# A change to a kernel

A Trainium2 kernel in raw Bass. Each change is traced through the code before it is run; then its result is given, and at the end why.

## The inputs

From the reference program:

~~~python
D_MODEL = 1024
BATCH = 1
SEQ = 1024
DEPTH = 1
HEAD_A = 64
N_HEADS_A = 8
C_A = N_HEADS_A * HEAD_A
R_DECAY = 64
R_ICLR = 64
R_VRES = 32
GN_EPS = HEAD_A * 1e-5
C_B = 512
CONV_W = 3
C_C = 512
POOL_WINDOWS = (2, 4, 8, 16)
N_POOL_GROUPS = 4
G_C = C_C // N_POOL_GROUPS
N_BRANCH = 3
BRANCH_W = 512
NORM_EPS = 1e-6
N_RWKV_IN = 4 * C_A + R_DECAY + R_ICLR
N_CONV_IN = 4 * C_B
N_POOL_IN = 2 * C_C
N_GATE_IN = N_BRANCH * D_MODEL
N_IN = N_RWKV_IN + N_CONV_IN + N_POOL_IN + N_GATE_IN
N_META = 16
CHUNK = 64
META_PAD = (-N_META) % CHUNK
N_FGROUPS = 4
FGROUP_DIM = 128
F_WIDTH = N_FGROUPS * FGROUP_DIM
N_HEADS = 8
HEAD_DK = 128
HEAD_DV = 128
QK_WIDTH = N_HEADS * HEAD_DK
V_WIDTH = N_HEADS * HEAD_DV
QKV_WIDTH = 2 * QK_WIDTH + V_WIDTH
CONV_K = 5
SPLIT_SIZES = (F_WIDTH, QKV_WIDTH, V_WIDTH, 4 * N_HEADS, D_MODEL, D_MODEL)
IN_WIDTH = sum(SPLIT_SIZES)
N_GROUPS = 8
EXPERTS_PER_GROUP = 8
N_EXPERTS = N_GROUPS * EXPERTS_PER_GROUP
TOP_K = 2
D_EXPERT = 256
def setup_inputs(seed=0):
    out = dict(first_inputs(seed))
    for name, value in second_inputs(seed + 1).items():
        if name != "x":
            out[name + "_2"] = value
    return out
def setup_inputs(seed=0):
    import zlib
    import numpy as np
    out = dict(_drawn_inputs(seed))
    spreads = {}
    factors = {'rwkv_w_up': 8.0,
     'rwkv_a0': 3.107,
     'rwkv_gn_b': 4.422,
     'a_log_bwd_2': 2.744,
     'out_norm_g_2': 3.628,
     'b_router_group_2': 17.89,
     'b_router_expert_2': 23.167}
    for name, (base, spread) in spreads.items():
        noise = np.random.default_rng([zlib.crc32(name.encode()), seed]).standard_normal(out[name].shape)
        drawn = base * np.exp(spread * noise) if base else spread * noise
        out[name] = jnp.asarray(drawn.astype(out[name].dtype))
    for name, factor in factors.items():
        out[name] = (out[name] * factor).astype(out[name].dtype)
    return out
~~~

## The kernel

This version passes the check below. Parts that the changes do not touch are left out, as marked.

~~~python
from contextlib import ExitStack, nullcontext
import numpy as np
import concourse.bass as bass
from concourse import mybir
F32 = mybir.dt.float32
I32 = mybir.dt.int32
F32R = mybir.dt.float32r
ALU = mybir.AluOpType
ACT = mybir.ActivationFunctionType
AX = mybir.AxisListType
ds = bass.ds
P = 128
D = 1024
KT = D // P
EPS = 1e-6
SEQ = 1024
N_META = 16
LEN = SEQ + N_META
C_BR = 512
CT = C_BR // P
N_RWKV_IN = 4 * C_BR + 128
N_CONV_IN = 4 * C_BR
N_POOL_IN = 2 * C_BR
N_IN = N_RWKV_IN + N_CONV_IN + N_POOL_IN + 3 * D
CONV_AT = N_RWKV_IN
POOL_AT = CONV_AT + N_CONV_IN
GATE_AT = POOL_AT + N_POOL_IN
RC = 64
# ... lines 29 to 31 left out
POOL_WINDOWS = (2, 4, 8, 16)
HEADS = 8
DK = 128
F_W = 512
QKV_AT = F_W
Z_AT = QKV_AT + 3 * HEADS * DK
AB_AT = Z_AT + HEADS * DK
GF_AT = AB_AT + 4 * HEADS
IN2 = GF_AT + 2 * D
# ... lines 41 to 47 stand in the diff
D_EXP = 256
BT = 64
N_BLK = (2 * LEN + N_EXP * (BT - 1)) // BT
TURN = 6
N_BLK += -N_BLK % TURN
N_SLOT = N_BLK * BT
MAX_BLK = -(-LEN // BT)
VACANT = 1 << 20
N_LOG = N_GRP + N_EXP
# ... lines 57 to 62 left out
class Steps:
    def __init__(self, eng, sem, base=0):
        self.eng, self.sem, self.base, self.n = eng, sem, base, 0
    def then(self, instruction):
        instruction.then_inc(self.sem, 1)
        self.n += 1
        self.eng.wait_ge(self.sem, self.base + self.n)
class Plan:
    def __init__(self, sem, keys):
        self.sem, self.keys, self.n = sem, keys, len(keys)
# ... lines 73 to 75 left out
    def begin(self, eng):
        eng.sem_inc(self.sem, 1)
    def wait_turn(self, eng, turn):
        eng.wait_ge(self.sem, turn * self.n + 1)
    def step(self, instruction, *key):
        assert self.keys[self.done % self.n] == key, (self.keys[self.done % self.n], key)
        self.done += 1
        instruction.then_inc(self.sem, 1)
    def wait(self, eng, turn, *key):
        eng.wait_ge(self.sem, turn * self.n + self.value[key])
# ... lines 86 to 94 left out
class Stage:
    def __init__(self, nc, ctx, name):
        self.nc, self.ctx, self.name, self.taken = nc, ctx, name, []
        ctx.callback(self.give_back)
    def give_back(self):
        self.nc.clear_and_free_semaphores(self.taken)
        self.nc.all_engine_barrier()
    def sb(self, name, shape, dt=F32):
        return self.ctx.enter_context(self.nc.sbuf_tensor(f"{self.name}_{name}_sb", shape, dt))
    def ps(self, name, shape, dt=F32):
        return self.ctx.enter_context(self.nc.psum_tensor(f"{self.name}_{name}_ps", shape, dt))
    def sem(self, name):
        self.taken.append(self.nc.alloc_semaphore(name=f"{self.name}_{name}"))
        return self.taken[-1]
    def sems(self, name, n=2):
        return [self.sem(f"{name}{k}") for k in range(n)]
def norm_project(nc, name, src, n_tok, rows, gain, w, first_pairs, peeled, second, dst, ident_d, rms_d, kept=None):
# ... lines 112 to 118 left out
    with ExitStack() as ctx:
        st = Stage(nc, ctx, name)
        h = st.sb("h", [P, 2, KT, rows])
        h_hi, h_lo = kept or [st.sb(n, [P, KT, n_tok], F32R) for n in ("h_hi", "h_lo")]
        ident = st.sb("ident", [P, P])
# ... lines 124 to 135 left out
        bank = st.ps("bank", [P, 8, 512])
# ... lines 137 to 150 left out
        stored = st.sems("tile_stored")
        block = ctx.enter_context(nc.Block())
# ... lines 153 to 172 left out
        def _(act):
# ... lines 174 to 178 left out
            with act.Fori(0, n_tiles // 2) as i:
                for s in range(2):
# ... lines 181 to 185 left out
                    act.activation(xn[:rows, s, :], x_in[:rows, s, :], ACT.Copy,
                                   scale=rstd[:rows, s:s + 1]).then_inc(xn_rdy, 1)
# ... lines 188 to 238 left out
        def _(pool):
            pool.wait_ge(consts, 48)
            with pool.Fori(0, n_tiles // 2) as i:
                for s in range(2):
                    pool.wait_ge(ssq_rdy, 2 * i + s + 1)
                    pool.tensor_tensor(ms[:rows, s:s + 1], ssq[:rows, s:s + 1], rms_cols[:rows, 0:1], ALU.add).then_inc(ms_rdy, 1)
                    pool.wait_ge(ms_rdy, 2 * i + s + 1)
                    pool.tensor_tensor(rstd[:rows, s:s + 1], ms[:rows, s:s + 1], rms_cols[:rows, 1:2],
                                       ALU.pow).then_inc(rstd_rdy, 1)
# ... lines 248 to 278 left out
class ProjectBeside:
# ... lines 280 to 289 left out
        self.bank = st.ps("tile_bank", [P, 2, len(self.pcs), 512])
# ... lines 291 to 295 left out
        self.stored = st.sems("tile_stored")
# ... lines 297 to 327 left out
    def store(self, act, i, u):
        s = u % 2
        act.wait_ge(self.mm_done, i * self.per + u + 3)
        act.wait_ge(self.stored[s], i * (8 * self.per) + 16 * (u // 2 + 1))
        for n, (a, m) in enumerate(self.pcs):
            last = act.activation(self.o_sb[:, s, a:a + m], self.bank[:, s, n, 0:m], ACT.Copy)
        last.then_inc(self.evac, 1)
        act.wait_ge(self.evac, i * self.per + u + 3)
        act.dma_start(self.dst[self.column_of(i, u), :], self.o_sb[:, s, :]).then_inc(self.stored[s], 16)
# ... lines 337 to 339 left out
def conv_branch(nc, pT, conv_w, ybT, project):
    with ExitStack() as ctx:
        st = Stage(nc, ctx, "conv")
        tiles = ProjectBeside(st, *project)
        W = conv_w.shape[1]
# ... lines 345 to 351 left out
        ld = st.sem("loaded")
        tp = st.sem("taps_loaded")
        silu = st.sem("silu_ready")
        step = st.sem("dve_step")
        out_rdy = st.sem("out_ready")
        stored = st.sem("stored")
        block = ctx.enter_context(nc.Block())
        src = pT[CONV_AT:CONV_AT + N_CONV_IN, :].rearrange("(q r) t -> r q t", q=4)
        @block.sync
        def _(sp):
            with sp.Fori(0, CT) as j:
                for u in range(2):
                    tiles.load(sp, j, u)
                sp.wait_ge(out_rdy, j + 1)
                sp.dma_start(inp[:, :, :], src[ds(j * P, P), :, :]).then_inc(ld, 16)
                sp.dma_start(taps_j[:, :], conv_w[ds(j * P, P), :]).then_inc(tp, 16)
                for u in range(2, tiles.per):
                    tiles.load(sp, j, u)
        @block.tensor
        def _(pe):
            tiles.begin_product(pe)
            with pe.Fori(0, CT) as j:
                for u in range(tiles.per):
                    tiles.product(pe, j, u)
# ... lines 376 to 417 left out
        st = Stage(nc, ctx, "pool")
        tiles = ProjectBeside(st, *project)
        G = len(POOL_WINDOWS)
# ... lines 421 to 424 left out
        scale = st.sb("scale", [P, G])
        inv = st.sb("inv_cnt", [P, G, SEQ])
        sums = st.sb("sums", [P, 2, pad + SEQ])
# ... lines 428 to 430 left out
        ps = st.ps("mixed", [P, 2, 2, 512])
        ld = st.sem("loaded")
        step = st.sem("dve_step")
# ... lines 434 to 437 left out
        stored = st.sem("stored")
        block = ctx.enter_context(nc.Block())
# ... lines 440 to 460 left out
        def _(act):
            tiles.begin_store(act)
            act.wait_ge(ld, 16 * n_ld)
            for g in range(G):
                act.activation(sz[:, g, :], z[:, g, :], ACT.Silu).then_inc(silu, 1)
            for g in range(G):
                for n in range(tiles.per):
                    tiles.store(act, g, n)
            tiles.end_store(act, G)
# ... lines 470 to 498 left out
        def _(pe):
            tiles.begin_product(pe)
            for g in range(G):
                for n in range(tiles.per):
                    tiles.product(pe, g, n)
                pe.wait_ge(ld, 16 * n_ld)
                pe.wait_ge(pooled_rdy, g + 1)
                if g >= 2:
                    pe.wait_ge(out_rdy, g - 1)
                for h in range(2):
                    last = pe.matmul(ps[:, g % 2, h, :], w[:, g, :], pooled[:, g, h * 512:(h + 1) * 512], start=True, stop=True)
                last.then_inc(mixed, 1)
# ... lines 511 to 513 left out
        st = Stage(nc, ctx, "prep")
        tiles = ProjectBeside(st, *project)
        N = SEQ
# ... lines 517 to 521 left out
        par = st.sb("params", [P, 9])
# ... lines 523 to 525 left out
        cmask = st.sb("chunk_mask", [P, N])
# ... lines 527 to 537 left out
        tmp = st.sb("tmp", [P, N])
# ... lines 539 to 543 left out
        pre = st.ps("pre", [P, 2, 2, 512])
        sums = pre
        cst = st.sem("consts_loaded")
        ld = st.sem("inputs_loaded")
        step = st.sem("dve_step")
# ... lines 549 to 561 left out
        z_rdy = st.sem("silu_ready")
        stored = st.sem("stored")
        block = ctx.enter_context(nc.Block())
        src = pT[0:4 * C_BR, :].rearrange("(q r) t -> r q t", q=4)
# ... lines 566 to 705 left out
def rwkv_scan(nc, ar_d, bk_d, v_d, wc_d, masks_d, yT_d):
    NP = CT
    ROUNDS = 5
    SLOTS = 4
    with ExitStack() as ctx:
        st = Stage(nc, ctx, "scan")
# ... lines 712 to 716 left out
        S = st.sb("S", [P, 2, NP, RC])
        gb = st.sb("gb", [P, 2, NP, 2, RC])
        gk = st.sb("gk", [P, 2, NP, 2, RC])
        tok = st.sb("tok", [P, 2, NP, 3, RC])
# ... lines 721 to 726 left out
        bank = st.ps("bank", [P, 8, 512])
        GB_B, GK_B, NT_B, TOK_B, P_B, U_B, Y_B, DS_B = 0, 2, 4, (3, 4, 2), 2, 5, 6, 7
        cst = st.sem("consts_loaded")
        ld = st.sems("chunk_loaded", SLOTS)
        zero = st.sem("zeroed")
        stored = st.sems("y_stored")
# ... lines 733 to 735 left out
        dv = Plan(st.sem("dve_prepared"), [("gb",), ("gk",), ("nT",), ("p0",), ("N", 1)]
                  + [k for r in later for k in ([("N", r)] if r < ROUNDS else []) + [("P", r - 1)]] + [("P", ROUNDS)])
        ac = Plan(st.sem("act_prepared"), [("tok", m) for m in range(3)] + [("T", r) for r in range(1, ROUNDS + 1)])
# ... lines 739 to 741 left out
        block = ctx.enter_context(nc.Block())
        N_LD = 3
        bv = lambda b, n=NP: bank[:, b, 0:n * RC].rearrange("p (a t) -> p a t", t=RC)
        half = [slice(RC * x, RC * x + RC) for x in range(2)]
# ... lines 746 to 896 left out
                    dv.step(v.tensor_tensor(pp[:, s, :, :], pp[:, s, :, :], bv(P_B), ALU.add), "P", r)
# ... lines 898 to 901 left out
                        dv.step(v.tensor_copy(n_[:, r % 2, :, :], bv(0)), "N", r)
# ... lines 903 to 914 left out
                dr.step(v.tensor_tensor(S[:, 1 - s, :, :], S[:, 1 - s, :, :], wc[:, :, ds(c, 1)].broadcast_to([P, NP, RC]), ALU.mult), "S")
# ... lines 916 to 955 left out
        st = Stage(nc, ctx, "fin")
        tiles = ProjectBeside(st, *project)
        N = SEQ
# ... lines 959 to 962 left out
        par = st.sb("par", [P, 2, CT])
# ... lines 964 to 970 left out
        cst = st.sem("consts_loaded")
        ld = st.sems("loaded")
# ... lines 973 to 978 left out
        step = st.sem("dve_step")
        out_rdy = st.sem("out_ready")
        stored = st.sems("stored")
        block = ctx.enter_context(nc.Block())
        @block.sync
        def _(sp):
            sp.dma_start(blk[:, :], blockmean_d).then_inc(cst, 16)
            sp.dma_start(eps[:, :], gn_eps_d).then_inc(cst, 16)
            sp.dma_start(par[:, 0, :], gn_w).then_inc(cst, 16)
            sp.dma_start(par[:, 1, :], gn_b).then_inc(cst, 16)
            for j in range(CT):
                s, rows = j % 2, slice(j * P, (j + 1) * P)
                for u in range(tiles.per):
                    tiles.load(sp, j, u)
                if j >= 2:
                    sp.wait_ge(out_rdy, j - 1)
                for dst, src in ((y, yT_d), (bon, bonus_d), (sz, sz_d)):
                    sp.dma_start(dst[:, s, :], src[rows, :]).then_inc(ld[s], 16)
# ... lines 997 to 1057 left out
def gate_merge_out(nc, name, n_tok, rows, branches, gates, w_out, post_gain, resid_in, resid_out, neghalf_d, copy=None):
# ... lines 1059 to 1064 left out
    with ExitStack() as ctx:
        st = Stage(nc, ctx, name)
# ... lines 1067 to 1075 left out
        tmp = st.sb("tmp", [P, n_tok])
# ... lines 1077 to 1091 left out
        bank = st.ps("bank", [P, 8, 512])
# ... lines 1093 to 1110 left out
        step = st.sem("sum_step")
# ... lines 1112 to 1120 left out
        stored = st.sems("out_stored")
        copied = st.sem("copied")
        block = ctx.enter_context(nc.Block())
# ... lines 1124 to 1213 left out
        def _(pool):
            pool.wait_ge(neghalf_ld, 16)
            if post_gain is not None:
                with pool.Fori(0, n_tiles // 2) as i:
                    for s in range(2):
                        pool.wait_ge(ms_rdy, 2 * i + s + 1)
                        pool.tensor_tensor(rstd[:rows, s:s + 1], ms[:rows, s:s + 1], neghalf[:rows, :], ALU.pow).then_inc(rstd_rdy, 1)
        @block.vector
        def _(dve):
# ... lines 1223 to 1260 left out
            def stage(i, s):
                at = mT[:, :, ds(i * (2 * rows) + s * rows, rows)]
# ... lines 1263 to 1301 left out
def heads_qkv(nc, p2T, taps_d, ones_d, eps_d, qT_d, kT_d, vT_d, project):
    with ExitStack() as ctx:
        st = Stage(nc, ctx, "qkv")
        tiles = ProjectBeside(st, *project)
        N, W = LEN, taps_d.shape[1]
# ... lines 1307 to 1319 left out
        bank = st.ps("bank", [P, 2, 512])
        cst = st.sem("consts_loaded")
        ld = st.sems("head_loaded", PER)
        x_used = st.sem("x_used")
        zero = st.sem("padding_zeroed")
        stored = st.sem("stored")
        sums = [(q, c) for q in range(2) for c in range(len(pcs))]
        dv = Plan(st.sem("dve_step"), [("conv", q, k) for q in range(3) for k in range(W)] + [("out", 0), ("out", 1)])
        ac = Plan(st.sem("act_step"), [(x, q) for q in range(2) for x in ("silu", "square")] + [("ln", *w) for w in sums]
                  + [("root", 0), ("root", 1), ("silu", 2)])
        pp = Plan(st.sem("sums_step"), [("sum", *w) for w in sums])
        block = ctx.enter_context(nc.Block())
        src = p2T[QKV_AT:Z_AT, :].rearrange("(q r) t -> r q t", q=3)
        tp = taps_d.rearrange("(q r) w -> r q w", q=3)
        @block.sync
        def _(sp):
            sp.dma_start(ones[:, :], ones_d).then_inc(cst, 16)
            sp.dma_start(eps[:, :], eps_d).then_inc(cst, 16)
            with sp.Fori(0, HEADS // PER) as g:
                for u in range(PER):
                    tiles.load(sp, g, TPH * u)
                    sp.wait_ge(x_used, PER * g + u + 1)
                    sp.dma_start(x[:, u, :, pad:pad + N], src[ds(g * (PER * P) + u * P, P), :, :]).then_inc(ld[u], 16)
                    sp.dma_start(taps[:, u, :, :], tp[ds(g * (PER * P) + u * P, P), :, :]).then_inc(ld[u], 16)
                    for n in range(1, TPH):
                        tiles.load(sp, g, TPH * u + n)
        @block.vector
        def _(v):
# ... lines 1348 to 1353 left out
            with v.Fori(0, HEADS // PER) as g:
                for u in range(PER):
                    h = PER * g + u
                    for q in range(3):
# ... lines 1358 to 1360 left out
                        if q == 2:
                            ac.wait_turn(v, h)
                        for k in range(W):
                            if k:
                                dv.wait(v, h, "conv", q, k - 1)
# ... lines 1366 to 1370 left out
                    dv.wait(v, h, "conv", 2, W - 1)
                    v.sem_inc(x_used, 1)
                    for q in range(2):
                        ac.wait(v, h, "root", q)
# ... lines 1375 to 1377 left out
        def _(t):
# ... lines 1379 to 1381 left out
            with t.Fori(0, HEADS // PER) as g:
                for u in range(PER):
                    h = PER * g + u
                    for n in range(TPH):
# ... lines 1386 to 1388 left out
                        ac.wait(t, h, "square", 1)
                        for j, (q, c) in enumerate(sums):
                            if j >= 2:
                                ac.wait(t, h, "ln", *sums[j - 2])
                            else:
                                ac.wait_turn(t, h)
# ... lines 1395 to 1397 left out
        def _(a_):
# ... lines 1399 to 1402 left out
            def roots(h):
# ... lines 1404 to 1407 left out
                for q in range(2):
                    ac.wait(a_, h, "ln", q, len(pcs) - 1)
                    ac.step(a_.activation(rn[:, q, :], rn[:, q, :], ACT.Exp, scale=-0.5), "root", q)
            def silu(h, q):
                dv.wait(a_, h, "conv", q, W - 1)
# ... lines 1413 to 1415 left out
                if q < 2:
                    ac.wait(a_, h, "silu", q)
                    ac.step(a_.activation(sq[:, q, :], s[:, q, :], ACT.Square), "square", q)
            def store(h, row):
                ac.wait(a_, h, "silu", 2)
                a_.dma_start(vT_d[ds(row, P), :], s[:, 2, :]).then_inc(stored, 16)
                for q, dst in ((0, qT_d), (1, kT_d)):
                    dv.wait(a_, h, "out", q)
                    a_.dma_start(dst[ds(row, P), :], o[:, q, :]).then_inc(stored, 16)
            with a_.Fori(0, HEADS // PER) as g:
                for u in range(PER):
                    h = PER * g + u
                    silu(h, 0)
                    tiles.store(a_, g, TPH * u)
                    silu(h, 1)
                    tiles.store(a_, g, TPH * u + 1)
                    roots(h)
                    silu(h, 2)
                    store(h, g * (PER * P) + u * P)
# ... lines 1435 to 1549 stand in the diff
        tot = st.sb("tot", [HD, NCH])
        totb = st.sb("totb", [P, HD, NCH])
# ... lines 1552 to 1558 stand in the diff
        pe = st.sem("transposed")
        gc_half = st.sem("half_ready")
        tt = st.sem("tot_stored")
        tb = st.sem("tot_loaded")
# ... lines 1563 to 1571 stand in the diff
            sp.dma_start(par[:, 0:1], alog_d).then_inc(ld, 16)
            sp.dma_start(par[:, 1:2], dtb_d).then_inc(ld, 16)
# ... lines 1574 to 1579 stand in the diff
            sp.wait_ge(tt, 16)
            sp.dma_start(totb[:, :, :].rearrange("p h c -> p (h c)"),
                         tot_d.rearrange("(a h) c -> a (h c)", a=1).broadcast_to([P, HD * NCH])).then_inc(tb, 16)
            sp.wait_ge(ac, 7)
            sp.dma_start(etot_d.rearrange("(a h) c -> a (h c)", a=1), etot[0:1, :, :].rearrange("p h c -> p (h c)")).then_inc(stored, 16)
# ... lines 1585 to 1608 stand in the diff
            c.then(v.tensor_tensor(tmp[:, :, 1, :], totb[0:ROWS, :, :], tok[:, :, 0, :], ALU.subtract))
            v.tensor_scalar(tok[:, :, 2, :], tok[:, :, 1, :], -1.0, None, ALU.mult).then_inc(gc_half, 1)
            v.wait_ge(gc_half, 2)
            v.wait_ge(ac, 6)
            c.then(v.tensor_scalar(tok[:, :, 3, :], tmp[:, :, 0, :], -1.0, None, ALU.mult))
# ... lines 1614 to 1640 stand in the diff
    ROUNDS = 5
    part = (slice(0, CA), slice(CA, P))
    rows = (slice(0, CA), slice(CA, R))
    PLACES = 3 * NCH
    with ExitStack() as ctx:
        st = Stage(nc, ctx, "dlt")
        ident = st.sb("ident", [P, P])
# ... lines 1648 to 1658 left out
        et = st.sb("etot", [P, 4, 2, NCH])
# ... lines 1660 to 1669 left out
        S = st.sb("S", [P, 2, 2, P])
# ... lines 1671 to 1679 left out
        bank = st.ps("bank", [P, 8, 512])
        U_B, DS_B, O_B, NT_B, P_B, A_B = 0, 1, 2, 3, 5, 7
        cst = st.sem("consts_loaded")
        filled = st.sem("constants_filled")
        gs_ld = st.sem("decays_loaded")
        k_ld = st.sems("k_and_q_loaded", 3)
        v_ld = st.sem("v_loaded")
        z_ld = st.sem("z_loaded")
        stored = st.sem("y_stored")
        dirs, halves = range(2), range(2)
# ... lines 1690 to 1693 left out
        NF = 3
# ... lines 1695 to 1721 left out
        ab = Plan(st.sem("act_inverted"), [("n", f) for f in range(NF)] + [("NT", *w) for w in powers] + [("pt", g) for g in halves])
# ... lines 1723 to 1741 left out
        block = ctx.enter_context(nc.Block())
# ... lines 1743 to 1833 left out
        def _(t):
# ... lines 1835 to 1838 left out
            def prepare(h):
# ... lines 1840 to 1854 left out
                for i, (x, g) in enumerate(FILLS):
# ... lines 1856 to 1862 left out
                    src = (kT if x == "kk" else qT)[:, s, :]
# ... lines 1864 to 1876 left out
            def invert(h):
# ... lines 1878 to 1906 left out
                for i, (r, u) in enumerate(powers):
# ... lines 1908 to 1913 left out
                    for j, m in enumerate(mats(u)):
# ... lines 1915 to 1917 left out
                        at = (2 * j + 1 if r < ROUNDS else j) * CA
# ... lines 1919 to 2040 left out
                    vb.step(v.tensor_tensor(pc[:, m, :], pc[:, m, :], blocks(p_bank(("P", r, u)), 4), ALU.add), "P", r, u)
# ... lines 2042 to 2251 left out
def route(nc, resid2, gain_d, w_rg, b_rg, w_re, b_re, cst_d, hn_d, slot_asg, weight_d, table_d):
    with ExitStack() as ctx:
        st = Stage(nc, ctx, "rt")
        R, NT = ROWS, NCH
        half = NT // 2
        ident = st.sb("ident", [P, P])
# ... lines 2258 to 2260 left out
        bias = st.sb("bias", [P, N_LOG])
        iota = st.sb("iota", [P, N_BLK])
        steps = st.sb("block_steps", [P, MAX_BLK])
        before = st.sb("before", [P, P])
# ... lines 2265 to 2294 left out
        bank = st.ps("bank", [P, 8, 512])
        cst = st.sem("consts_loaded")
# ... lines 2297 to 2307 left out
        dv = st.sem("dve_step")
        ac = st.sem("act_step")
# ... lines 2310 to 2314 left out
        stored = st.sem("stored")
        block = ctx.enter_context(nc.Block())
# ... lines 2317 to 2324 left out
        at = {}
        @block.sync
        def _(sp):
            for dst, src in loads:
                sp.dma_start(dst, src).then_inc(cst, 16)
            sp.dma_start(slot_asg.rearrange("(p c) a -> p (c a)", p=BT), cst_d["vacant"]).then_inc(vacant, 16)
            with sp.Fori(0, half) as i:
                for s in range(2):
                    sp.wait_ge(hn_rdy, 2 * i + s + 1)
                    sp.dma_start(x_in[:R, s, :], resid2[ds(i * (2 * R) + s * R, R), :]).then_inc(x_ld[s], 16)
            sp.wait_ge(tab_rdy, 1)
            sp.dma_start(table_d, tab_i[:, :]).then_inc(stored, 16)
            sp.wait_ge(wt_rdy, 1)
            sp.dma_start(weight_d.rearrange("(t r) j -> r t j", r=R), wt[:, :, :]).then_inc(stored, 16)
            sp.wait_ge(stored, 32)
# ... lines 2340 to 2483 left out
def expert_blocks(nc, hn_d, slot_asg, table_d, wg_d, wu_d, wd_d, ident_d, y_d):
    with ExitStack() as ctx:
        st = Stage(nc, ctx, "ex")
        PAIRS = N_BLK // 2
        PT = TURN // 2
        M = D_EXP // P
        WS = TURN
        XS = PT
        H = D // 2
        assert M == 2 and 2 * BT == P
        ident = st.sb("ident", [P, P])
# ... lines 2495 to 2498 left out
        tok = st.sb("tok", [P, PAIRS + 2], I32)
# ... lines 2500 to 2510 left out
        bank = st.ps("bank", [P, 8, 512])
        X_B, GU_B, HT_B, Y_B = 0, 2, 4, 6
        cst = st.sem("consts_loaded")
# ... lines 2514 to 2531 left out
        y_done = st.sem("y_done")
        y_rdy = st.sem("y_ready")
        stored = st.sems("y_stored")
        block = ctx.enter_context(nc.Block())
        def in_use(eng, i, q):
            return eng.If(i * PT + q < pairs[eng])
        def done(i, b, before=0):
            return i * TURN + (b + 1 + before)
        def pair(i, q, before=0):
# ... lines 2541 to 2611 left out
        def _(t):
# ... lines 2613 to 2627 left out
            def gate_up(i, b):
                s, at, ws = (b // 2) % XS, (b % 2) * BT, b % WS
# ... lines 2630 to 2721 left out
def combine(nc, resid2, y_d, weight_d, gain_d, neghalf_d, out):
    with ExitStack() as ctx:
        st = Stage(nc, ctx, "out")
        NT = SEQ // P
# ... lines 2726 to 2736 left out
        cst = st.sem("consts_loaded")
        ld = st.sems("loaded")
        half = st.sem("first_added")
# ... lines 2740 to 2744 left out
        stored = st.sems("stored")
        block = ctx.enter_context(nc.Block())
        @block.sync
        def _(sp):
            sp.dma_start(gain[:, :], gain_d.rearrange("(a d) -> a d", a=1).broadcast_to([P, D])).then_inc(cst, 16)
            sp.dma_start(neghalf[:, :], neghalf_d).then_inc(cst, 16)
            with sp.Fori(0, NT // 2) as i:
                for s in range(2):
                    sp.wait_ge(acc_rdy, 2 * i + s + 1)
                    rows = ds(i * (2 * P) + (N_META + s * P), P)
                    sp.dma_start(y[:, s, :, :].rearrange("p j d -> p (j d)"), y_d.rearrange("(t j) d -> t (j d)", j=2)[rows, :]).then_inc(ld[s], 16)
                    sp.dma_start(wt[:, s, :], weight_d[rows, :]).then_inc(ld[s], 16)
                    sp.dma_start(res[:, s, :], resid2[rows, :]).then_inc(ld[s], 16)
        @block.gpsimd
        def _(g):
            g.wait_ge(cst, 32)
            with g.Fori(0, NT // 2) as i:
                for s in range(2):
                    g.wait_ge(ms_rdy, 2 * i + s + 1)
                    g.tensor_tensor(rstd[:, s:s + 1], ms[:, s:s + 1], neghalf[:, :], ALU.pow).then_inc(rstd_rdy, 1)
        @block.vector
        def _(v):
            v.sem_inc(acc_rdy, 2)
            v.wait_ge(cst, 32)
            with v.Fori(0, NT // 2) as i:
                for s in range(2):
                    v.wait_ge(ld[s], i * 48 + 48)
                    v.scalar_tensor_tensor(acc[:, s, 0, :], y[:, s, 0, :], wt[:, s, 0:1], res[:, s, :], ALU.mult, ALU.add).then_inc(half, 1)
                    v.wait_ge(half, 2 * i + s + 1)
# ... lines 2774 to 2782 left out
        def _(a):
            for q in stored:
                a.sem_inc(q, 16)
            with a.Fori(0, NT // 2) as i:
                for s in range(2):
                    a.wait_ge(acc_rdy, 2 * i + s + 3)
                    a.activation(junk[:, s, :], acc[:, s, 1, :], ACT.Square, accum_out=ssq[:, s:s + 1]).then_inc(ssq_rdy, 1)
                for s in range(2):
                    a.wait_ge(o_rdy, 2 * i + s + 1)
                    a.dma_start(out[ds(i * (2 * P) + s * P, P), :], o[:, s, :]).then_inc(stored[s], 16)
            for q in stored:
                a.wait_ge(q, 16 * (NT // 2 + 1))
def constants():
    t = np.arange(P)
    one = np.ones((P, P))
    same = np.kron(np.eye(2), np.ones((64, 64)))
    up_strict, up, low_strict = (t[:, None] < t[None, :]), (t[:, None] <= t[None, :]), (t[:, None] > t[None, :])
# ... lines 2800 to 2807 stand in the diff
        "gn_eps": np.full((P, 1), GN_EPS),
        "neghalf": np.full((P, 1), -0.5),
        "blockones": same,
        "blockmean": same / 64,
        "chunk_mask": (np.arange(SEQ) % RC != 0)[None, :],
        "masks": up_strict,
        "chunk_masks": np.tile(np.stack([m[:RC, :RC] for m in (up_strict, up, low_strict, np.eye(P))], axis=1), (2, 1, 1)),
# ... lines 2815 to 2817 left out
        "dirs": np.arange(HD)[:, None] // HEADS == np.arange(2)[None, :],
        "dmask": np.where(np.stack([s <= r, s >= r], axis=1), 3e38, -1e4),
        "strict": s != r,
        "eye_blocks": np.eye(P)[:, :64] + np.eye(P)[:, 64:],
        "chan": np.concatenate([np.cos(ang_c), -np.sin(ang_c)], axis=1),
        "iota": np.arange(N_BLK)[None, :],
# ... lines 2824 to 2830 stand in the diff
    return np.ascontiguousarray(v.reshape(-1, P).T)
def laid_out(a):
    mu = a["mu_shift"][0]
    per_channel = [a[k][0].reshape(-1) for k in ("rwkv_w0", "rwkv_a0", "rwkv_k_k", "rwkv_k_a", "rwkv_r_k")]
    return {
        "pre_norm_cols": columns(a["pre_norm_w"][0]),
# ... lines 2837 to 2848 left out
def build(nc, t, c, out):
# ... lines 2850 to 2883 left out
    p2T = scratch("p2T", [IN2, LEN])
    qT_d, kT_d, vT_d, ydT = (scratch(n, [HEADS * DK, LEN]) for n in ("qT", "kT", "vT", "ydT"))
    yfT = scratch("yfT", [F_W, LEN])
    gc_d = scratch("gc", [HD, LEN])
    tot_d = scratch("tot", [HD, NCH])
    etot_d = scratch("etot", [HD, NCH])
    sc_d = scratch("sc", [HD, ROWS, 6 * NCH])
    resid2 = scratch("resid2", [LEN, D])
    with ExitStack() as kept_ctx:
        kept = [kept_ctx.enter_context(nc.sbuf_tensor(f"in2_{n}_sb", [P, KT, LEN], F32R)) for n in ("h_hi", "h_lo")]
        norm_project(nc, "in2", resid, LEN, ROWS, t["norm1_cols"], t["w_in_2"][0], Z_AT // (2 * P), (AB_AT, 4 * HEADS),
                     (GF_AT, 0), p2T, c["ident"], c["rms_cols"], kept)
# ... lines 2896 to 2904 stand in the diff
                   [p2T[GF_AT:GF_AT + D, :], p2T[GF_AT + D:, :]], t["w_out_2"][0], None, resid, resid2, c["neghalf"])
    hn_d = scratch("hn", [LEN, D])
    slot_asg = scratch("slot_asg", [N_SLOT, 1])
    weight_d = scratch("weight", [LEN, 2])
    table_d = scratch("table", [1, N_BLK + 1], I32)
    y_d = scratch("y", [2 * LEN, D])
# ... lines 2911 to 2929 left out
~~~

## The check

Each version is built for the chip and then run in the instruction-level simulator with its race detector on. The run must end, and the outputs must be finite and agree with the reference within bounds. A version can fail by a data race, a semaphore race, a deadlock, NaN or inf, wrong values, a read of memory that it has not written, or a refusal by the build. The simulator fills memory that was never written with NaN and refuses most reads of bytes that still belong to an earlier tile.

## Change 1, to the kernel above

~~~diff
--- before.py
+++ after.py
@@ -41,7 +41,8 @@
 ROWS = 104
 NCH = LEN // ROWS
 HD = 2 * HEADS
-HALF_W = -(-(LEN // 2 + 1) // 48) * 48
+FOLD = LEN // 4 + 1
+FOLD_R = FOLD // 3
 GROUPS = ((0, 4), (4, 4), (8, 2))
 N_GRP = 8
 N_EXP = 64
@@ -1435,115 +1436,30 @@
                     tiles.store(a_, g, TPH * u + 2)
             a_.wait_ge(stored, HEADS * 48 + 48)
             tiles.end_store(a_, HEADS // PER)
-def fourier(nc, p2T, chan_d, seq_d, yfT):
+def fourier_and_decays(nc, p2T, chan_d, fold_d, yfT, alog_d, dtb_d, dirs_d, chunk_mask_d, ident_d, gc_d, tot_d, etot_d, sc_d):
     with ExitStack() as ctx:
         st = Stage(nc, ctx, "four")
-        N, R = LEN, ROWS
+        N, H, Q = LEN, LEN // 2, LEN // 4
         G = F_W // P
-        half = N // 2 + 1
-        half_pcs = [(i * (HALF_W // 3), HALF_W // 3) for i in range(3)]
-        B_AT = 256
-        ZS = NCH // 2
-        chan = st.sb("chan", [P, 2 * P])
-        seq = st.sb("seq", [R, 2, NCH, HALF_W])
+        FC = FOLD // FOLD_R
+        chan = st.sb("chan", [P, 2, P])
+        fold = st.sb("fold", [FOLD_R, 4, FC, FOLD])
         f = st.sb("f", [P, 2, N])
-        z = st.sb("z", [R, NCH, 2, P])
-        ya = st.sb("ya", [P, HALF_W])
-        yf = st.sb("yf", [P, N])
-        bank = st.ps("bank", [P, 5, 512])
-        Z_B, Y_B = 0, 2
-        cst = st.sem("cosines_loaded")
-        cst_seq = st.sem("sines_loaded")
-        f_ld = st.sems("group_loaded")
-        f_used = st.sem("group_used")
-        stored = st.sem("yf_stored")
-        pz = Plan(st.sem("pe_channels"), [("z", k) for k in range(ZS)])
-        az = Plan(st.sem("act_channels"), [("z", k) for k in range(ZS)])
-        py = Plan(st.sem("pe_tokens"), [("y", i) for i in range(3)])
-        ay = Plan(st.sem("act_first_term"), [("y", i) for i in range(3)])
-        dy = Plan(st.sem("dve_sum"), [("y", i) for i in range(3)])
-        block = ctx.enter_context(nc.Block())
-        @block.sync
-        def _(sp):
-            sp.dma_start(chan[:, :], chan_d).then_inc(cst, 16)
-            for i in range(G // 2):
-                for s in range(2):
-                    sp.wait_ge(f_used, 2 * i + s + 1)
-                    sp.dma_start(f[:, s, :], p2T[(2 * i + s) * P:(2 * i + s + 1) * P, :]).then_inc(f_ld[s], 16)
-                if i == 0:
-                    for m in range(2):
-                        sp.dma_start(seq[:, m, :, :], seq_d[m].rearrange("(c t) u -> t c u", t=R)).then_inc(cst_seq, 16)
-        @block.tensor
-        def _(t):
-            pz.begin(t)
-            py.begin(t)
-            t.wait_ge(cst, 16)
-            with t.Fori(0, G // 2) as i:
-                for s in range(2):
-                    g = 2 * i + s
-                    t.wait_ge(f_ld[s], i * 16 + 16)
-                    az.wait_turn(t, g)
-                    for k in range(ZS):
-                        if k >= 2:
-                            az.wait(t, g, "z", k - 2)
-                        for j in range(2):
-                            c = 2 * k + j
-                            last = t.matmul(bank[:R, Z_B + k % 2, j * 256:(j + 1) * 256], f[:, s, c * R:(c + 1) * R], chan[:, :], start=True, stop=True)
-                        pz.step(last, "z", k)
-                    az.wait(t, g, "z", ZS - 1)
-                    t.wait_ge(cst_seq, 32)
-                    dy.wait_turn(t, g)
-                    for n, (a, w) in enumerate(half_pcs):
-                        for m, at in enumerate((0, B_AT)):
-                            for c in range(NCH):
-                                last = t.matmul(bank[:, Y_B + n, at:at + w], z[:, c, m, :], seq[:, m, c, a:a + w],
-                                                start=(c == 0), stop=(c == NCH - 1))
-                        py.step(last, "y", n)
-        @block.scalar
-        def _(a_):
-            az.begin(a_)
-            ay.begin(a_)
-            a_.sem_inc(stored, 16)
-            a_.sem_inc(f_used, 2)
-            with a_.Fori(0, G) as g:
-                py.wait_turn(a_, g)
-                for k in range(ZS):
-                    pz.wait(a_, g, "z", k)
-                    az.step(a_.activation(z[:, 2 * k:2 * k + 2, :, :].rearrange("t c m w -> t (c m w)"), bank[:R, Z_B + k % 2, :], ACT.Copy), "z", k)
-                a_.sem_inc(f_used, 1)
-                dy.wait_turn(a_, g)
-                for n, (a, w) in enumerate(half_pcs):
-                    py.wait(a_, g, "y", n)
-                    ay.step(a_.activation(ya[:, a:a + w], bank[:, Y_B + n, 0:w], ACT.Copy), "y", n)
-                dy.wait(a_, g, "y", 2)
-                a_.dma_start(yfT[ds(g * P, P), :], yf[:, :]).then_inc(stored, 16)
-            a_.wait_ge(stored, G * 16 + 16)
-        @block.vector
-        def _(v):
-            dy.begin(v)
-            with v.Fori(0, G) as g:
-                v.wait_ge(stored, g * 16 + 16)
-                for n, (a, w) in enumerate(half_pcs):
-                    ay.wait(v, g, "y", n)
-                    b = min(a + w, half)
-                    second = bank[:, Y_B + n, B_AT:B_AT + w]
-                    v.tensor_tensor(yf[:, a:b], ya[:, a:b], second[:, 0:b - a], ALU.add)
-                    a_, b_ = max(a, 1), min(a + w, N - half + 1)
-                    dy.step(v.tensor_tensor(yf[:, N - a_:N - b_:-1], ya[:, a_:b_], second[:, a_ - a:b_ - a], ALU.subtract), "y", n)
-def delta_decays(nc, p2T, alog_d, dtb_d, dirs_d, chunk_mask_d, ident_d, gc_d, tot_d, etot_d, sc_d):
-    with ExitStack() as ctx:
-        st = Stage(nc, ctx, "dec")
-        N = LEN
+        sums = st.sb("sums", [P, 2, 2, H + 1])
+        x = st.sb("folded", [P, 2, 4, FOLD])
+        z = st.sb("z", [FOLD_R, 2, 4, FC, P])
+        sines = st.sb("sines", [P, 2, FOLD])
+        yf = st.sb("yf", [P, 2, N])
         par = st.sb("par", [HD, 2])
         dirs = st.sb("dirs", [HD, 2])
         cmask = st.sb("cmask", [HD, N])
         ident = st.sb("ident", [P, P])
         a = st.sb("a", [HD, N])
         b = st.sb("b", [HD, N])
-        x = st.sb("x", [HD, N])
+        xs = st.sb("x", [HD, N])
         ab = st.sb("ab", [HD, N])
         ea = st.sb("ea", [HD, 1])
-        g = st.sb("g", [HD, N])
+        g_ = st.sb("g", [HD, N])
         pre = st.sb("pre", [HD, N])
         suf = st.sb("suf", [HD, N])
         gc = st.sb("gc", [HD, N])
@@ -1552,7 +1468,20 @@
         etot = st.sb("etot", [P, HD, NCH])
         tok = st.sb("tok", [ROWS, HD, 6, NCH])
         tmp = st.sb("tmp", [ROWS, HD, 2, NCH])
-        ps = st.ps("tr", [ROWS, 2, 512])
+        bank = st.ps("bank", [P, 8, 512])
+        Z_B, Y_B, D_B = 0, 3, 7
+        CE, CO, SE, SO = range(4)
+        cst = st.sem("cosines_loaded")
+        fold_ld = st.sem("folded_tables_loaded")
+        f_ld = st.sems("group_loaded")
+        summed = st.sem("group_summed")
+        folded = st.sem("group_folded")
+        z_done = st.sem("channels_done")
+        z_rdy = st.sem("channels_ready")
+        y_done = st.sem("tokens_done")
+        sines_rdy = st.sem("sines_ready")
+        y_rdy = st.sem("yf_ready")
+        y_st = st.sems("yf_stored")
         ld = st.sem("loaded")
         dv = st.sem("dve_step")
         ac = st.sem("act_step")
@@ -1563,9 +1492,16 @@
         stored = st.sem("stored")
         block = ctx.enter_context(nc.Block())
         rows = p2T[AB_AT:GF_AT, :].rearrange("(d w h) t -> w d h t", d=2, w=2)
-        by_chunk = lambda z: z[:, :].rearrange("p (c t) -> p c t", t=ROWS)
+        by_chunk = lambda q: q[:, :].rearrange("p (c t) -> p c t", t=ROWS)
+        tr = lambda n: bank[:ROWS, D_B, n * (NCH * HD):(n + 1) * (NCH * HD)].rearrange("t (c h) -> t h c", h=HD)
         @block.sync
         def _(sp):
+            def load_group(g):
+                if g >= 2:
+                    sp.wait_ge(summed, 2 * (g - 1))
+                sp.dma_start(f[:, g % 2, :], p2T[g * P:(g + 1) * P, :]).then_inc(f_ld[g % 2], 16)
+            load_group(0)
+            sp.dma_start(chan[:, :, :], chan_d.rearrange("p (m c) -> p m c", m=2)).then_inc(cst, 16)
             for d in range(2):
                 sp.dma_start(a[8 * d:8 * d + 8, :], rows[0, d]).then_inc(ld, 16)
                 sp.dma_start(b[8 * d:8 * d + 8, :], rows[1, d]).then_inc(ld, 16)
@@ -1574,6 +1510,10 @@
             sp.dma_start(dirs[:, :], dirs_d).then_inc(ld, 16)
             sp.dma_start(cmask[:, :], chunk_mask_d.broadcast_to([HD, N])).then_inc(ld, 16)
             sp.dma_start(ident[:, :], ident_d).then_inc(ld, 16)
+            load_group(1)
+            sp.dma_start(fold[:, :, :, :], fold_d).then_inc(fold_ld, 16)
+            load_group(2)
+            load_group(3)
             sp.wait_ge(dv, 9)
             sp.dma_start(tot_d, tot[:, :]).then_inc(tt, 16)
             sp.dma_start(gc_d, gc[:, :]).then_inc(stored, 16)
@@ -1585,24 +1525,141 @@
             sp.wait_ge(dv, 15)
             sp.dma_start(sc_d.rearrange("h t k -> t h k"), tok[:, :, :, :].rearrange("t h k c -> t h (k c)")).then_inc(stored, 16)
             sp.wait_ge(stored, 48)
+        @block.tensor
+        def _(t):
+            t.wait_ge(cst, 16)
+            def channels(g):
+                s = g % 2
+                t.wait_ge(folded, g + 1)
+                if g:
+                    t.wait_ge(z_rdy, FC * g)
+                for c in range(FC):
+                    for k in range(4):
+                        last = t.matmul(bank[:FOLD_R, Z_B + c, k * P:(k + 1) * P], x[:, s, k, c * FOLD_R:(c + 1) * FOLD_R], chan[:, k // 2, :],
+                                        start=True, stop=True)
+                    last.then_inc(z_done, 1)
+            def tokens(g):
+                s = g % 2
+                t.wait_ge(z_rdy, FC * (g + 1))
+                if g:
+                    t.wait_ge(sines_rdy, 2 * g)
+                    t.wait_ge(y_rdy, 4 * g)
+                else:
+                    t.wait_ge(fold_ld, 16)
+                for k in (SE, CE, SO, CO):
+                    for c in range(FC):
+                        last = t.matmul(bank[:, Y_B + k, 0:FOLD], z[:, s, k, c, :], fold[:, k, c, :], start=(c == 0), stop=(c == FC - 1))
+                    last.then_inc(y_done, 1)
+            channels(0)
+            for g in range(G):
+                if g + 1 < G:
+                    channels(g + 1)
+                tokens(g)
+                if g == 1:
+                    t.wait_ge(ld, 16 * 9)
+                    for n, (src, q) in enumerate(((gc, (dv, 9)), (b, (ac, 1)))):
+                        t.wait_ge(*q)
+                        for c in range(NCH):
+                            at = n * (NCH * HD) + c * HD
+                            last = t.transpose(bank[:ROWS, D_B, at:at + HD], src[:, c * ROWS:(c + 1) * ROWS], ident[:HD, :HD])
+                        last.then_inc(pe, 1)
+        @block.scalar
+        def _(s):
+            c = Steps(s, ac)
+            def take_channels(g):
+                for n in range(FC):
+                    s.wait_ge(z_done, FC * g + n + 1)
+                    if g >= 2:
+                        s.wait_ge(y_done, 4 * (g - 1))
+                    s.activation(z[:, g % 2, :, n, :], bank[:FOLD_R, Z_B + n, :].rearrange("p (k w) -> p k w", k=4), ACT.Copy).then_inc(z_rdy, 1)
+            def take_sines(g):
+                if g:
+                    s.wait_ge(y_rdy, 4 * g)
+                for n in range(2):
+                    s.wait_ge(y_done, 4 * g + 2 * n + 1)
+                    s.activation(sines[:, n, :], bank[:, Y_B + SE + n, 0:FOLD], ACT.Copy).then_inc(sines_rdy, 1)
+            def store(g):
+                s.wait_ge(y_rdy, 4 * g + 4)
+                s.dma_start(yfT[g * P:(g + 1) * P, :], yf[:, g % 2, :]).then_inc(y_st[g % 2], 16)
+            s.wait_ge(ld, 16 * 9)
+            c.then(s.activation(b[:, :], b[:, :], ACT.Sigmoid))
+            c.then(s.activation(ea[:, :], par[:, 0:1], ACT.Exp))
+            take_channels(0)
+            s.wait_ge(dv, 2)
+            c.then(s.activation(ab[:, :], ab[:, :], ACT.Exp, scale=-1.0))
+            c.then(s.activation(ab[:, :], ab[:, :], ACT.Ln, bias=1.0))
+            take_channels(1)
+            take_sines(0)
+            store(0)
+            take_channels(2)
+            take_sines(1)
+            store(1)
+            s.wait_ge(dv, 12)
+            c.then(s.activation(tmp[:, :, 0, :], tok[:, :, 0, :], ACT.Exp))
+            c.then(s.activation(tmp[:, :, 1, :], tmp[:, :, 1, :], ACT.Exp))
+            c.then(s.activation(etot[:, :, :], totb[:, :, :], ACT.Exp))
+            take_channels(3)
+            take_sines(2)
+            store(2)
+            take_sines(3)
+            store(3)
+            for q in y_st:
+                s.wait_ge(q, 32)
         @block.vector
         def _(v):
             c = Steps(v, dv)
+            v.memset(x[:, :, :, :].rearrange("p s k t -> p (s k t)"), 0.0).then_inc(folded, 1)
+            def fold_group(g):
+                s = g % 2
+                fs, plus, minus = f[:, s, :], sums[:, s, 0, :], sums[:, s, 1, :]
+                v.wait_ge(f_ld[s], 16 * (g // 2) + 16)
+                v.tensor_tensor(plus[:, 1:H], fs[:, 1:H], fs[:, N - 1:H:-1], ALU.add)
+                v.tensor_copy(plus[:, 0:H + 1:H], fs[:, 0:H + 1:H]).then_inc(summed, 1)
+                v.tensor_tensor(minus[:, 1:H], fs[:, 1:H], fs[:, N - 1:H:-1], ALU.subtract).then_inc(summed, 1)
+                v.wait_ge(summed, 2 * g + 2)
+                if g >= 2:
+                    v.wait_ge(z_done, FC * (g - 1))
+                v.tensor_tensor(x[:, s, CE, 0:Q], plus[:, 0:Q], plus[:, H:Q:-1], ALU.add)
+                v.tensor_copy(x[:, s, CE, Q:Q + 1], plus[:, Q:Q + 1])
+                v.tensor_tensor(x[:, s, CO, 0:Q], plus[:, 0:Q], plus[:, H:Q:-1], ALU.subtract)
+                v.tensor_tensor(x[:, s, SE, 1:Q], minus[:, 1:Q], minus[:, H - 1:Q:-1], ALU.subtract)
+                v.tensor_tensor(x[:, s, SO, 1:Q], minus[:, 1:Q], minus[:, H - 1:Q:-1], ALU.add)
+                v.tensor_copy(x[:, s, SO, Q:Q + 1], minus[:, Q:Q + 1]).then_inc(folded, 1)
+            def take_tokens(g):
+                s = g % 2
+                if g >= 2:
+                    v.wait_ge(y_st[s], 16)
+                for n in range(2):
+                    v.wait_ge(y_done, 4 * g + 2 * n + 2)
+                    v.wait_ge(sines_rdy, 2 * g + n + 1)
+                    cos, sin = bank[:, Y_B + CE + n, :], sines[:, n, :]
+                    if n == 0:
+                        v.tensor_tensor(yf[:, s, 0:H + 1:2], sin[:, 0:Q + 1], cos[:, 0:Q + 1], ALU.add).then_inc(y_rdy, 1)
+                        last = v.tensor_tensor(yf[:, s, N - 2:H:-2], cos[:, 1:Q], sin[:, 1:Q], ALU.subtract)
+                    else:
+                        v.tensor_tensor(yf[:, s, 1:H:2], sin[:, 0:Q], cos[:, 0:Q], ALU.add).then_inc(y_rdy, 1)
+                        last = v.tensor_tensor(yf[:, s, N - 1:H:-2], cos[:, 0:Q], sin[:, 0:Q], ALU.subtract)
+                    last.then_inc(y_rdy, 1)
+            fold_group(0)
             v.wait_ge(ld, 16 * 9)
-            c.then(v.tensor_scalar(x[:, :], a[:, :], par[:, 1:2], None, ALU.add))
-            c.then(v.scalar_tensor_tensor(ab[:, :], x[:, :], -1.0, x[:, :], ALU.mult, ALU.max))
+            c.then(v.tensor_scalar(xs[:, :], a[:, :], par[:, 1:2], None, ALU.add))
+            c.then(v.scalar_tensor_tensor(ab[:, :], xs[:, :], -1.0, xs[:, :], ALU.mult, ALU.max))
+            fold_group(1)
             v.wait_ge(ac, 4)
-            c.then(v.scalar_tensor_tensor(x[:, :], x[:, :], 0.0, ab[:, :], ALU.max, ALU.add))
-            c.then(v.tensor_scalar(g[:, :], x[:, :], ea[:, 0:1], -1.0, ALU.mult, ALU.mult))
-            c.then(v.tensor_tensor_scan(pre[:, :], cmask[:, :], g[:, :], 0.0, ALU.mult, ALU.add))
+            c.then(v.scalar_tensor_tensor(xs[:, :], xs[:, :], 0.0, ab[:, :], ALU.max, ALU.add))
+            c.then(v.tensor_scalar(g_[:, :], xs[:, :], ea[:, 0:1], -1.0, ALU.mult, ALU.mult))
+            c.then(v.tensor_tensor_scan(pre[:, :], cmask[:, :], g_[:, :], 0.0, ALU.mult, ALU.add))
             c.then(v.tensor_copy(tot[:, :], by_chunk(pre)[:, :, ROWS - 1]))
-            c.then(v.tensor_tensor(suf[:, :], g[:, :], pre[:, :], ALU.subtract))
+            c.then(v.tensor_tensor(suf[:, :], g_[:, :], pre[:, :], ALU.subtract))
             c.then(v.tensor_tensor(by_chunk(suf), by_chunk(suf), tot[:, :].unsqueeze(2).broadcast_to([HD, NCH, ROWS]), ALU.add))
             v.tensor_scalar(gc[:, :], pre[:, :], dirs[:, 0:1], None, ALU.mult).then_inc(gc_half, 1)
             v.wait_ge(gc_half, 1)
             c.then(v.scalar_tensor_tensor(gc[:, :], suf[:, :], dirs[:, 1:2], gc[:, :], ALU.mult, ALU.add))
+            take_tokens(0)
+            fold_group(2)
+            take_tokens(1)
+            fold_group(3)
             v.wait_ge(pe, 2)
-            tr = lambda n: ps[:, n, 0:NCH * HD].rearrange("t (c h) -> t h c", h=HD)
             c.then(v.tensor_copy(tok[:, :, 0, :], tr(0)))
             c.then(v.tensor_copy(tok[:, :, 1, :], tr(1)))
             v.wait_ge(tb, 16)
@@ -1614,27 +1671,8 @@
             c.then(v.tensor_copy(tok[:, :, 4, :], tmp[:, :, 1, :]))
             c.then(v.tensor_copy(tok[:, :, 5, :], tmp[:, :, 0, :]))
             assert c.n == 15
-        @block.scalar
-        def _(s):
-            c = Steps(s, ac)
-            s.wait_ge(ld, 16 * 9)
-            c.then(s.activation(b[:, :], b[:, :], ACT.Sigmoid))
-            c.then(s.activation(ea[:, :], par[:, 0:1], ACT.Exp))
-            s.wait_ge(dv, 2)
-            c.then(s.activation(ab[:, :], ab[:, :], ACT.Exp, scale=-1.0))
-            c.then(s.activation(ab[:, :], ab[:, :], ACT.Ln, bias=1.0))
-            s.wait_ge(dv, 12)
-            c.then(s.activation(tmp[:, :, 0, :], tok[:, :, 0, :], ACT.Exp))
-            c.then(s.activation(tmp[:, :, 1, :], tmp[:, :, 1, :], ACT.Exp))
-            c.then(s.activation(etot[:, :, :], totb[:, :, :], ACT.Exp))
-        @block.tensor
-        def _(t):
-            t.wait_ge(ld, 16 * 9)
-            for n, (src, q) in enumerate(((gc, (dv, 9)), (b, (ac, 1)))):
-                t.wait_ge(*q)
-                for c in range(NCH):
-                    last = t.transpose(ps[:, n, c * HD:(c + 1) * HD], src[:, c * ROWS:(c + 1) * ROWS], ident[:HD, :HD])
-                last.then_inc(pe, 1)
+            take_tokens(2)
+            take_tokens(3)
 def delta_scan(nc, p2T, qT_d, kT_d, vT_d, gc_d, etot_d, sc_d, dmask_d, strict_d, ident_d, eye_d, gout_d, ydT):
     R, N, H = ROWS, LEN, HEADS
     CA = 64
@@ -2800,8 +2838,10 @@
     cnt = np.minimum(np.arange(1, SEQ + 1)[None, :], np.array(POOL_WINDOWS)[:, None])
     r, s = np.arange(ROWS)[:, None], np.arange(ROWS)[None, :]
     ang_c = 2 * np.pi * (np.outer(t, t) % P) / P
-    u = np.arange(LEN)
-    ang_s = 2 * np.pi * (np.outer(u, u) % LEN) / LEN
+    u = np.arange(FOLD)
+    ang = [2 * np.pi * (np.outer(u, f) % LEN) / LEN for f in (2 * u, 2 * u + 1)]
+    folded = np.stack([np.cos(ang[0]), np.cos(ang[1]), np.sin(ang[0]), np.sin(ang[1])])
+    folded = folded.reshape(4, FOLD // FOLD_R, FOLD_R, FOLD).transpose(2, 0, 1, 3)
     c = {
         "ident": np.eye(P),
         "rms_cols": np.stack([np.full(P, EPS), np.full(P, -0.5)], axis=1),
@@ -2824,7 +2864,7 @@
         "block_steps": BT * np.arange(MAX_BLK)[None, :],
         "asg_id": np.arange(2 * LEN).reshape(NCH, ROWS, 2).transpose(1, 0, 2),
         "vacant": VACANT + 2 * np.arange(N_SLOT).reshape(BT, N_BLK),
-        "seq": np.stack([np.cos(ang_s), np.sin(ang_s)])[:, :, :HALF_W] / np.sqrt(LEN * P),
+        "folded": folded / np.sqrt(LEN * P),
     }
     return {k: np.ascontiguousarray(v, dtype=np.float32) for k, v in c.items()}
 def columns(v):
@@ -2896,9 +2936,8 @@
         head_turns = HEADS // 2
         heads_qkv(nc, p2T, t["conv2_taps_cols"], c["ones"], c["rms_cols"], qT_d, kT_d, vT_d,
                   (kept, LEN, t["w_in_2"][0], p2T, (Z_AT, HEADS // head_turns), (GF_AT, 2 * KT // head_turns)))
-    fourier(nc, p2T, c["chan"], c["seq"], yfT)
-    delta_decays(nc, p2T, t["a_log_cols"], t["dt_bias_cols"], c["dirs"], c["chunk_mask2"], c["ident"],
-                 gc_d, tot_d, etot_d, sc_d)
+    fourier_and_decays(nc, p2T, c["chan"], c["folded"], yfT, t["a_log_cols"], t["dt_bias_cols"], c["dirs"], c["chunk_mask2"], c["ident"],
+                       gc_d, tot_d, etot_d, sc_d)
     delta_scan(nc, p2T, qT_d, kT_d, vT_d, gc_d, etot_d, sc_d, c["dmask"], c["strict"], c["ident"], c["eye_blocks"],
                t["out_norm_cols"], ydT)
     gate_merge_out(nc, "mix2", LEN, ROWS, [(t["w_fourier_2"][0], yfT), (t["w_delta_2"][0], ydT)],
~~~

### Trace

1. The hunks in order.
 - Constants: `HALF_W` goes; `FOLD = 1040//4+1 = 261` and `FOLD_R = 87` arrive.
 - `fourier` and `delta_decays` merge into one stage. Buffers are `chan`, `fold`, `f`, `sums`, `x` (folded), `z`, `sines`, `yf`, with the decay tiles renamed `xs` and `g_`.
 - PSUM: one 8-bank tensor, Z_B 0-2, Y_B 3-6, D_B 7. New semaphores are `fold_ld`, `f_ld`, `summed`, `folded`, `z_done`, `z_rdy`, `y_done`, `sines_rdy`, `y_rdy`, `y_st`.
 - Sync queue: `load_group(0..3)` placed around the decay loads.
 - PE, ACT and DVE bodies: Fourier work interleaved with decay work.
 - Old ACT and PE decay blocks removed, their content moved.
 - Constants `folded` replaces `seq`; the call site follows.

2. Space. Per partition: fold 12528, f 8320, sums 8336, x 8352, z 12288, sines 2088, yf 8320, nine [16,1040] tiles 37440, the rest about 8 KB. Near 106 KB, far under the 208 KiB usable. Banks: Z uses 4*128 = 512 columns, Y uses 261, D uses 2*160 = 320. Each fits one bank.

3. Is the folding algebra right? `plus[1:520]` takes `fs[1:520]` and `fs[1039:520:-1]`, 519 elements each. `plus` at 0 and 520 comes from the strided copy `0:H+1:H`. CE and CO use `plus[0:260]` with `plus[520:260:-1]`, 260 each. SE and SO use `minus[1:260]` with `minus[519:260:-1]`, 259 each. `minus[0]` and `minus[520]` are never written and never read. For even frequencies the cosine is symmetric about H/2 and the sine antisymmetric, for odd ones the reverse, which matches the signs. Elements not written (CO at 260, SE at 0 and 260, SO at 0) must be zero, and the memset supplies them. That closes the algebra.

4. Tables. `folded` stacks cos even, cos odd, sin even, sin odd, matching CE, CO, SE, SO = 0..3. The reshape (4,3,87,261) and transpose (2,0,1,3) put position c*87+p on partition p, the same split as `x[:, s, k, c*FOLD_R:...]`. `chan[:, k // 2, :]` gives cos for 0,1 and -sin for 2,3. The scale stays. The table agrees with its use.

5. Outputs. Even: `yf[0:521:2]` has 261 elements against `0:Q+1`; `yf[1038:520:-2]` has 259 against `1:Q`. Odd: `1:520:2` has 260 and `1039:520:-2` has 260. Every column is written once.

6. Loads of `f`. `load_group(2)` waits `summed` >= 2, and group 0 gives two increments, the last on its final reader of `f`. `load_group(3)` waits 4. Closed by `sp.wait_ge(summed, 2 * (g - 1))`.

7. Who feeds `x` to PE? `channels(g)` waits `t.wait_ge(folded, g + 1)`. The increments of `folded`, in DVE order, are: `v.memset(x[...], 0.0).then_inc(folded, 1)` giving 1, then the last `tensor_copy` of `fold_group(0)` giving 2, of group 1 giving 3, group 2 giving 4, group 3 giving 5.
 - g=0 waits for 1, which the memset alone meets.
 - g=1 waits for 2, which `fold_group(0)` meets, while `x` slot 1 is filled by `fold_group(1)` at 3.
 - g=3 waits for 4, which `fold_group(2)` meets, while slot 1 is rewritten at 5.
 Every trip is one short.

8. Does something else order `channels(0)` behind `fold_group(0)`? PE's only earlier wait is `t.wait_ge(cst, 16)`, the `chan` load. That DMA is issued after `load_group(0)`, but its completion is unrelated to DVE's adds; the Trainium skill's page "DMA: Bandwidth & Descriptors" says completion is not FIFO per issuing engine, and in any case DVE runs the sums and folds only after the `f` data lands. So PE's matmuls reading `x[:, 0, k, ...]` have no edge to DVE's writes `x[:, s, CE, 0:Q]` and the following five. Could the `if g:` wait on `z_rdy` help? For g=0 it is absent. For g=1 it waits 3, meaning ACT evacuated group 0, which follows PE alone and not `fold_group(1)`. No line orders them.

9. The reverse side: `fold_group(0)` and `fold_group(1)` wait for nothing from PE, since `z_done` is waited only for g >= 2. Thus read and write of slots 0 and 1 are concurrent in both directions. For g=2, `fold_group(2)` waits `z_done` >= 3, so only the read at `channels(2)` against the write of fold 2 lies open: its wait is 3, met by fold 1.

10. Could this be a semaphore race instead? All increments of `folded` are on DVE, in queue order, so value 1 always means the memset. The wait is determinate but names the wrong producer.

11. The remaining handshakes. `y_done` runs SE 1, CE 2, SO 3, CO 4; ACT waits 4g+1 and 4g+3, DVE 4g+2 and 4g+4. `tokens(g)` waits `sines_rdy` 2g and `y_rdy` 4g before overwriting banks 3-6. `z` slot reuse waits `y_done` 4(g-1), which is tokens(g-2). `yf` reuse waits `y_st[s]` 16. All close.

12. Deadlock? ACT gives ac 3,4 after dv 2, before `take_channels(1)`. DVE reaches `take_tokens(0)` after ac 4. PE transposes after tokens(1), needing dv 9 and ac 1, both earlier. ACT waits dv 12 after `store(1)`; DVE gets there through pe 2 and tb 16, and SP issues the tot load after dv 9. `take_tokens(2)` comes after the decay copies, while ACT is already free after ac 7. The order is acyclic, and the run can proceed.

13. Weighing. Even with every wait counted, PE reads of `x` are unordered with DVE's fold writes from the first group. The values read would be the memset zeros or partly folded data, so wrong values would follow, but the unordered access itself comes first and exists on every schedule. The expectation is that the race detector reports PE against DVE on the folded tile.

Verdict before the run: it fails with a data race (chance of passing: 3 in 100).

### Result

The version failed with a data race.

~~~text
RaceCondition: Single-core race (core 0)
WRITE(four_folded_sb) without proper synchronization with prior op READ(four_folded_sb) which is PE instruction #11729, but this WRITE is only synchronized with PE instructions through #11728.
Prior Instruction I-10766 :  PE Matmult wait:S[four_group_folded]>=1 out=[dt.float32@four_bank_ps_set:[[4096, 87], [1, 128]]] in=[dt.float32@four_chan_sb_set:[[256, 128], [1, 128]], dt.float32@four_folded_sb_set:[[2088, 128], [1, 87]]] start_tensor_calc=True stop_tensor_calc=True tile_size=(128, 128) tile_position=(0, 0) 
Current Instruction I-10988 : DVE TensorTensor wait:S[four_group_summed]>=2 out=[dt.float32@four_folded_sb_set:[[2088, 128], [1, 260]]] in=[dt.float32@four_sums_sb_set:[[2084, 128], [1, 260]], dt.float32@four_sums_sb_set+520:[[2084, 128], [-1, 260]]] op=AluOpType.add 
~~~

## Trying a fix

Step 7 found this fault. The prior PE Matmult waits only for S[four_group_folded]>=1, which the memset supplies, while the current DVE TensorTensor is the CE fold write of fold_group(0). Group g is folded at count g + 2, so channels must wait for that.

~~~diff
--- before.py
+++ after.py
@@ -1531,5 +1531,5 @@
             def channels(g):
                 s = g % 2
-                t.wait_ge(folded, g + 1)
+                t.wait_ge(folded, g + 2)
                 if g:
                     t.wait_ge(z_rdy, FC * g)
~~~

The counts 2 to 5 now follow folds 0 to 3, so each read of x follows its writes; slot reuse is already held by z_done. The new risk is a deadlock: channels(2) needs fold 2, which follows take_tokens(0), and channels(3) needs fold 3, after take_tokens(1). PE issues tokens(0) and tokens(1) ahead of those waits, so no cycle forms. A hidden second fault is the remaining doubt. Chance of passing: 92 in 100.

The patched version passed the check.

The pass confirms, in the simulator and its race detector, that each `channels(g)` now follows the last write of `fold_group(g)`; the patched version was not run on a chip. The patch cures the fault. It gives up no valid overlap: while group g+1 is folded into the other slot, PE may still read group g. The code shows no other wait on `folded` to mend.

## Why change 1 failed

The rule is that when two engines access the same bytes of a tile and at least one of them writes, semaphores must order the two accesses. It comes from the message and from the Trainium skill's architecture overview, which calls unsynchronised concurrent access a real hazard. Before the change PE multiplied `f` directly, behind `t.wait_ge(f_ld[s], i * 16 + 16)`, with no vector write in between. A chip would be harmed too: PE could multiply zeros or half-folded data, or, from group 2 on, data folded two groups earlier and still in the slot.

The trace in hindsight. The forecast was right, and by the reported cause. Step 7 decided it, by counting the memset as the first increment of `folded` and finding each of the four trips one short. Step 9 named the missing reverse edge, which is the side the message prints: DVE's write after PE's read. Both deciding steps hold. The pass of the patched version bears out, for the simulator, the closings on tables, output columns, remaining handshakes and deadlock in steps 3 to 6, 11 and 12. The wrong values foreseen in step 13 are likely, but no run showed them. Two details of the trace are off, and neither bears on the fault. Step 1 lists `f_ld` as new, though the old `fourier` had it. Step 3 says the unwritten elements of `x` must be zero; the `folded` table is zero there up to rounding, so they need only be initialised to modest finite values, which the memset ensures.

To carry over. When a counting semaphore also receives an initial increment from a memset or other set-up instruction on the producer, recount the value after each group's last write and compare it with the consumer's wait on the first and last trips.
